# A change to a kernel

A Trainium2 kernel in Tile for eight cores. Each change is traced through the code before it is run; then its result is given, and at the end why.

## The inputs

From the reference program:

~~~python
D_MODEL = 1024
BATCH = 1
SEQ = 256
DEPTH = 2
DEC_BATCH = 1
DEC_SEQ = 2048
PAST_LEN = 128
GRID_W = 64
HEAD_DIM = 64
EPS = 1e-6
NEG = -1e30
NA_HEADS = 8
NA_WIN_H = 8
NA_WIN_W = 16
WB_HEADS = 8
WB_KV_HEADS = 2
WB_WINDOW = 128
WB_BLOCK = 128
T5_BUCKETS = 32
T5_MAX_DIST = 128
MLA_HEADS = 16
MLA_Q_RANK = 256
MLA_KV_RANK = 128
MLA_NOPE = 64
MLA_ROPE = 32
MLA_V = 64
ROPE_THETA = 10000.0
MLA_QBLOCK = 128
NA_W = NA_HEADS * HEAD_DIM
WB_QW = WB_HEADS * HEAD_DIM
WB_KVW = WB_KV_HEADS * HEAD_DIM
EVEN_MIX = NA_W + WB_QW
EVEN_IN = 3 * NA_W + WB_QW + 2 * WB_KVW + EVEN_MIX
ODD_MIX = MLA_HEADS * MLA_V
ODD_IN = MLA_Q_RANK + MLA_KV_RANK + MLA_ROPE + ODD_MIX
N_EVEN = (DEPTH + 1) // 2
N_ODD = DEPTH // 2
kernel_name = "hybrid_natten_swa_mla_encoder"
_drawn_inputs = setup_float32
def setup_float32(seed: int = 0) -> dict:
    key = jax.random.key(0)
    ks = jax.random.split(key, 21)
    D = D_MODEL
    def nrm(k, shape, s):
        return jax.random.normal(k, shape, jnp.float32) * s
    return {
        "x_prompt": nrm(ks[0], (BATCH, SEQ, D), 1.0),
        "x_sample": nrm(ks[1], (DEC_BATCH, DEC_SEQ, D), 1.0),
        "c_prompt": nrm(ks[2], (BATCH, D), 1.0),
        "c_sample": nrm(ks[3], (DEC_BATCH, D), 1.0),
        "ada_w": nrm(ks[4], (DEPTH, D, 3 * D), 0.5 * D ** -0.5),
        "ada_b": nrm(ks[5], (DEPTH, 3 * D), 0.02),
        "norm_g": 1.0 + nrm(ks[6], (DEPTH, D), 0.02),
        "t5_bias": nrm(ks[7], (T5_BUCKETS, WB_HEADS), 0.1),
        "ev_w_in": nrm(ks[8], (N_EVEN, D, EVEN_IN), D ** -0.5),
        "na_rpb": nrm(ks[9], (N_EVEN, NA_HEADS, 2 * NA_WIN_H - 1, 2 * NA_WIN_W - 1), 0.1),
        "wb_sink": nrm(ks[10], (N_EVEN, WB_HEADS), 0.5),
        "ev_w_out": nrm(ks[11], (N_EVEN, EVEN_MIX, D), EVEN_MIX ** -0.5),
        "mla_w_in": nrm(ks[12], (N_ODD, D, ODD_IN), D ** -0.5),
        "mla_q_norm": 1.0 + nrm(ks[13], (N_ODD, MLA_Q_RANK), 0.02),
        "mla_w_qb": nrm(ks[14], (N_ODD, MLA_Q_RANK, MLA_HEADS * (MLA_NOPE + MLA_ROPE)), MLA_Q_RANK ** -0.5),
        "mla_kv_norm": 1.0 + nrm(ks[15], (N_ODD, MLA_KV_RANK), 0.02),
        "mla_w_kvb": nrm(ks[16], (N_ODD, MLA_KV_RANK, MLA_HEADS * (MLA_NOPE + MLA_V)), MLA_KV_RANK ** -0.5),
        "mla_w_out": nrm(ks[17], (N_ODD, ODD_MIX, D), ODD_MIX ** -0.5),
        "final_g": 1.0 + nrm(ks[18], (D,), 0.02),
    }
def setup_float32(seed=0):
    import zlib
    import numpy as np
    out = dict(_drawn_inputs(seed))
    spreads = {}
    factors = {'ada_b': 6.11,
     'norm_g': 8.0,
     't5_bias': 8.0,
     'na_rpb': 8.0,
     'wb_sink': 8.0,
     'mla_q_norm': 8.0,
     'mla_kv_norm': 8.0,
     'final_g': 2.9}
    for name, (base, spread) in spreads.items():
        noise = np.random.default_rng([zlib.crc32(name.encode()), seed]).standard_normal(out[name].shape)
        drawn = base * np.exp(spread * noise) if base else spread * noise
        out[name] = __import__('jax').numpy.asarray(drawn.astype(out[name].dtype))
    for name, factor in factors.items():
        out[name] = (out[name] * factor).astype(out[name].dtype)
    return out
def setup_inputs():
    return {k: jnp.asarray(v).astype(jnp.bfloat16) for k, v in setup_float32(0).items()}
~~~

## The kernel

This version passes the check below. Parts that the changes do not touch are left out, as marked.

~~~python
import numpy as np
import ml_dtypes
from contextlib import ExitStack
from concourse import bass, mybir
from concourse.bass import MemoryType
BF = mybir.dt.bfloat16
F16 = mybir.dt.float16
F32 = mybir.dt.float32
F32R = mybir.dt.float32r
AF = mybir.ActivationFunctionType
ALU = mybir.AluOpType
AX = mybir.AxisListType
ALL = [list(range(8))]
CORES = ("core_a", "core_b", "hbm")
NEG = -1e30
EPS = 1e-6
T = 288
def input_shard_spec():
    return {
        "x_sample": (None, CORES, None),
        "x_prompt": (None, CORES, None),
        "ada_w": (None, None, CORES),
        "ada_b": (None, CORES),
        "na_rpb": (None, CORES, None, None),
        "t5_bias": (None, CORES),
        "wb_sink": (None, CORES),
    }
def t5_bucket(rel):
    nb = 16
    ret = (rel > 0).astype(np.int32) * nb
    n = np.abs(rel)
    large = 8 + (np.log(np.maximum(n, 1) / 8) / np.log(128 / 8) * 8).astype(np.int32)
    large = np.minimum(large, nb - 1)
    return ret + np.where(n < 8, n, large)
def rope_tab():
    inv = 1.0 / (10000.0 ** (np.arange(0, 32, 2, dtype=np.float32) / np.float32(32)))
    ang = np.arange(2048, dtype=np.float32)[:, None] * inv.astype(np.float32)[None, :]
    c, s = np.cos(ang).T.astype(np.float32), np.sin(ang).T.astype(np.float32)
    cc = np.concatenate([c, c], 0)
    ss = np.concatenate([-s, s], 0)
    return np.concatenate([cc, ss, cc, ss], 0)
def kernel(tc, ins, outs):
# ... lines 43 to 45 left out
    def coll(dsts, issue, wait_total=None):
        with tc.collective(replica_groups=ALL, shared_outs=dsts, sems=1) as cc:
            (recv,) = cc.sems
            n = issue(cc, recv)
            cc.wait_inc(recv, n, acquire=dsts)
    def a2a(pairs):
        def issue(cc, recv):
            n = 0
            for d, s in pairs:
                n += cc.remote_dma_broadcast_einops(d, s, remote_sem=recv, rearrange="R p S f -> S p R f")
            return n
        coll([d for d, _ in pairs], issue)
    def ag(pairs):
        def issue(cc, recv):
            n = 0
            for d, s in pairs:
                n += cc.remote_dma_broadcast_einops(d, s, remote_sem=recv, repeat="R p f -> S p R f")
            return n
        coll([d for d, _ in pairs], issue)
    cp = st.enter_context(tc.sbuf_pool(name="const", bufs=1, side="left"))
    dr = st.enter_context(tc.tile_pool(name="dram", bufs=1, space=MemoryType.DRAM))
    eye = np.eye(128, dtype=np.float32)
    E = mybir.EngineType
    MAN = {E.PE, E.Activation, E.DVE, E.Pool}
    idb = cp.tile([128, 128], BF, name="idb")
    id16 = cp.tile([128, 128], F16, name="id16")
    id32r = cp.tile([128, 128], F32R, name="id32r")
    ones_r = cp.tile([128, 128], F32R, name="ones_r")
    eps = cp.tile([128, 1], F32, name="eps")
    half = cp.tile([128, 4], F32, name="half")
    junk1 = cp.tile([128, 1], F32, name="junk1")
    xT = cp.tile([128, 8, T], BF, name="xT")
    x1T = cp.tile([128, 8, T], F32, name="x1T")
    vec = cp.tile([128, 33], F32, name="vec")
    csr = cp.tile([128, 2, 2, 8], F16, name="csr")
    mods = [cp.tile([128, 8, 6], F32, name=f"mod{l}") for l in range(2)]
    gsv = cp.tile([128, 2, 2, 8], F32, name="gsv")
    gtv = cp.tile([128, 2, 2, 8], F32, name="gtv")
    def mod_view(l):
        return mods[l][:].rearrange("p r (j s) -> p s (r j)", s=2)
    def shift(l, s, k):
        return mods[l][:, k // 3, (k % 3) * 2 + s:(k % 3) * 2 + s + 1]
    nc.vector.memset(eps[:], EPS)
    nc.vector.memset(half[:], -0.5)
    nc.vector.memset(ones_r[:].bitcast(F32), 1.0)
    nc.scalar.activation(junk1[:], eps[:], AF.Tanh)
    t5c = cp.tile([33, 1], BF, name="t5c")
# ... lines 93 to 95 left out
    sg0 = w0.tile([128, 8, T], F16, name="sg0")
    oTs = [w0.tile([128, 8, 128 + 32 * x], F16, name=f"oTs{x}") for x in range(2)]
    oTd = [w0.tile([128, 8, 128 + 32 * x], F16, name=f"oTd{x}") for x in range(2)]
    og0 = [w0.tile([128, 8, 128 + 32 * x], F16, name=f"og0{x}") for x in range(2)]
    l0 = ExitStack()
    wp = l0.enter_context(tc.sbuf_pool(name="l0", bufs=1, side="left"))
    dq_s = wp.tile([128, 8, 256], F32R, name="dq_s")
    dq_p = wp.tile([128, 8, 32], F32R, name="dq_p")
    dn_s = wp.tile([128, 8, 256], F32R, name="dn_s")
    dn_p = wp.tile([128, 8, 32], F32R, name="dn_p")
    dw_s = wp.tile([128, 8, 256], F32R, name="dw_s")
    dw_p = wp.tile([128, 8, 32], F32R, name="dw_p")
    TT = wp.tile([128, 14, 64], F32, name="TT")
    TTi = wp.tile([128, 8, 64], F32, name="TTi")
    T5 = wp.tile([128, 384], F32, name="T5")
    nsink = wp.tile([128, 1], F32, name="nsink")
    sinkc = wp.tile([128, 1], F32, name="sinkc")
    wg = wp.tile([128, 8, 1024], BF, name="wg")
    vna = wp.tile([128, 18, 65], F16, name="vna")
    vod = wp.tile([128, 16, 65], F16, name="vod")
    vwb = wp.tile([128, 18, 65], F16, name="vwb")
    es = wp.tile([128, 9, 2, 2], F32, name="es")
    tg0 = wp.tile([128, T], F32, name="tg0")
    h16 = wp.tile([128, 8, T], F16, name="h16")
    def mod_mm(l, ada, pm):
        for j in range(3):
            for k in range(8):
                nc.tensor.matmul(pm[:, j, :], ada[:, k, 128 * j:128 * j + 128],
                                 csr[:, :, :, k].rearrange("p a s -> p (a s)"), start=(k == 0), stop=(k == 7))
    def mod_send(l, pm, pool):
        mt = pool.tile([128, 3, 2], F32, name=f"mt{l}")
        ms = pool.tile([128, 3, 2], F32, name=f"ms{l}")
        nc.vector.tensor_tensor(out=mt[:], in0=pm[:, :, 2:4], in1=vec[:, 24 + 3 * l:27 + 3 * l].unsqueeze(2).to_broadcast([128, 3, 2]), op=ALU.add)
        nc.vector.tensor_tensor(out=ms[:], in0=pm[:, :, 0:2], in1=mt[:], op=ALU.add)
        ag([(mods[l][:], ms[:].rearrange("p j s -> p (j s)"))])
    def mod_vecs(l):
        nc.vector.scalar_tensor_tensor(out=gsv[:, l], in0=mod_view(l)[:, :, 8:16], scalar=1.0,
                                       in1=vec[:, 8 * l:8 + 8 * l].unsqueeze(1).to_broadcast([128, 2, 8]), op0=ALU.add, op1=ALU.mult)
    def mod_gate(l):
        nc.vector.tensor_scalar(out=gtv[:, l], in0=mod_view(l)[:, :, 16:24], scalar1=0.5, scalar2=None, op0=ALU.mult)
    NG = 3
    def gate_mm(j, pg):
        for k in range(8):
            for a in range(2):
                nc.tensor.matmul(pg[64 * a:64 * a + 64, :], wg[:, k, 512 * a + 64 * j:512 * a + 64 * j + 64], h16[:, k, :], start=(k == 0), stop=(k == 7))
    def gate_act(j, pg, pool):
        tg = tg0
        nc.scalar.activation(tg[:], pg[:], AF.Tanh, scale=0.5)
        nc.vector.scalar_tensor_tensor(out=sg0[:, j, :], in0=tg[:], scalar=1.0, in1=pg[:], op0=ALU.add, op1=ALU.mult)
    with ExitStack() as s1:
        p1 = s1.enter_context(tc.sbuf_pool(name="p1", bufs=1, side="right"))
        ps = s1.enter_context(tc.psum_pool(name="ps1", bufs=1))
        pkc = p1.tile([16, 128], BF, name="pkc")
        pk = p1.tile([33, 128], BF, name="pk")
        ada0 = p1.tile([128, 8, 384], BF, name="ada0", tag="snd", bufs=2)
        xs = p1.tile([128, 3, 1024], BF, name="xs", tag="snd", bufs=2)
# ... lines 152 to 167 left out
        bnd = p1.tile([31, 128], BF, name="bnd")
# ... lines 169 to 171 left out
        cmask = p1.tile([128, 64], F32, name="cmask")
        rT = p1.tile([31, 15], BF, name="rT")
        t5b = p1.tile([33, 128], BF, name="t5b")
# ... lines 175 to 178 left out
        ohs = p1.tile([33, 512], BF, name="ohs")
        nc.gpsimd.dma_start(out=sinkc[:], in_=ins["wb_sink"][0:1, 0:1].to_broadcast([128, 1]))
        stgs = {}
        def load(key, lo, hold=False):
            t = stgs[key] = p1.tile([128, 8, 256], BF, name="stg", tag="stg", bufs=4)
            if hold:
                nc.vector.memset(t[:, 0, 0:1], 0.0)
            nc.sync.dma_start(out=t[:], in_=wsrc[:, :, lo:lo + 256])
        def conv(key, parts, eng="vvsp"):
            t = stgs.pop(key)
            for src, dst in parts:
                for i, e in enumerate(eng):
                    ks = slice(2 * i, 2 * i + 2)
                    o, s = dst[:, ks], t[:, ks, src].rearrange("p k (h d) -> p k h d", d=64)
                    if e == "v":
                        nc.vector.tensor_copy(o, s)
                    elif e == "s":
                        nc.scalar.copy(o, s)
                    else:
                        nc.gpsimd.tensor_copy(o, s)
        wr_wb = p1.tile([128, 8, 2, 128], F32R, name="wr_wb")
        wr = {}
        def wr_new(key):
            wr[key] = p1.tile([128, 8, 4, 128], F32R, name="wr", tag="wr", bufs=3)
        pv = ps.tile([128, 64], BF, name="pv")
        nc.tensor.transpose(pv[:, 0:16], pkc[:, :], idb[0:16, 0:16])
        th = p1.tile([128, 16], F32, name="th")
        cs = p1.tile([128, 16], F32, name="cs")
        nc.scalar.activation(th[:], pv[:, 0:16], AF.Tanh, scale=0.5)
        ssq = p1.tile([128, 4], F32, name="ssq")
# ... lines 209 to 222 left out
        def tr(g0, n, early):
            pt = ps.tile([128, 3, T], BF, name="pt", tag="pt", bufs=2)
            pts_.append((g0, n, pt))
            for j in range(n):
                k = g0 + j
                for b in range(3):
                    w = 128 if b < 2 else 32
                    nc.tensor.transpose(pt[:, j, 128 * b:128 * b + w], xs[0:w, b, 128 * k:128 * k + 128], idb[0:w, 0:w])
            if early:
                nc.scalar.copy(xT[:, g0:g0 + n, :], pt[:, 0:n, :])
        tr(0, 3, True)
        tr(3, 3, True)
        pw = ps.tile([128, 64], BF, name="pw", tag="pv")
        nc.tensor.transpose(pw[:, 0:33], pk[:, :], idb[0:33, 0:33])
        rs = p1.tile([128, 4], F32, name="rs")
# ... lines 238 to 240 left out
        pm = ps.tile([128, 3, 4], F32, name="pm")
# ... lines 242 to 246 left out
        pR = ps.tile([128, T], F32, name="pR")
# ... lines 248 to 250 left out
        R = jnk[:, 1024:1024 + T]
# ... lines 252 to 261 left out
        xn = p1.tile([128, 8, T], F32, name="xn")
        for g0, n, pt in list(pts_):
# ... lines 264 to 268 left out
        hT = p1.tile([128, 8, T], F32R, name="hT")
# ... lines 270 to 293 left out
        def proj(wt, i):
            pp = ps.tile([128, T], F32, name="pp", tag="pp", bufs=3)
            for k in range(8):
                nc.tensor.matmul(pp[:], wt[:, k, i, :], hT[:, k, :], start=(k == 0), stop=(k == 7))
            return pp
        sw = p1.tile([128, 8, T], F32R, name="sw", tag="snd", bufs=2)
        for g in range(2):
            pp = proj(wr_wb, g)
            for j in range(4):
                if j % 2:
                    nc.vector.tensor_copy(sw[:, 4 * g + j, :], pp[:])
                else:
                    nc.scalar.copy(sw[:, 4 * g + j, :], pp[:])
        a2a([(dw_s[:], sw[:, :, 0:256]), (dw_p[:], sw[:, :, 256:T])])
        wr_new("q0")
        conv("q0", [(slice(0, 256), wr["q0"][:, :, :, 0:64])])
        conv("b0", [(slice(0, 256), wr["q0"][:, :, :, 64:128])])
        sn = p1.tile([128, 8, T], F32R, name="sn", tag="snd", bufs=2)
        for h in range(8):
            pp = proj(wr[f"n{h // 4}"], h % 4)
            if h % 2:
                nc.vector.tensor_copy(sn[:, h, :], pp[:])
            else:
                nc.scalar.copy(sn[:, h, :], pp[:])
            if h == 4:
                wr_new("q1")
                conv("q1", [(slice(0, 256), wr["q1"][:, :, :, 0:64])])
            if h == 5:
                conv("b1", [(slice(0, 256), wr["q1"][:, :, :, 64:128])])
        a2a([(dn_s[:], sn[:, :, 0:256]), (dn_p[:], sn[:, :, 256:T])])
        def pbm(hf):
            pb = ps.tile([128, 32, 15], F32, name="pb", tag="pt", bufs=2)
            for i in range(32):
                c1 = 32 * hf + i
                for g in range(2):
                    nc.tensor.matmul(pb[64 * g:64 * g + 64, i, :], bnd[:, 63 - c1:127 - c1], rT[:], start=True, stop=True)
            return pb
        def tta(pb, hf):
            for g, d0 in ((0, 1), (1, 0)):
                sl = slice(64 * g, 64 * g + 64)
                nc.vector.tensor_tensor(out=TT[sl, :, 32 * hf:32 * hf + 32], in0=pb[sl, :, d0:d0 + 14].rearrange("p c d -> p d c"),
                                        in1=cmask[sl, 32 * hf:32 * hf + 32].unsqueeze(1).to_broadcast([64, 14, 32]), op=ALU.add)
        sq_ = p1.tile([128, 8, T], F32R, name="sqq", tag="snd", bufs=2)
        for h in range(8):
            if h == 1:
                nc.vector.tensor_copy(t5b[:], t5c[:, 0:1].to_broadcast([33, 128]))
                pt5 = ps.tile([128, 512], F32, name="pt5", tag="pt", bufs=2)
# ... lines 341 to 343 left out
                t5d = dr.tile([128, 512], F32, name="t5d")
# ... lines 345 to 348 left out
            if h in (2, 4):
                tta(pbm(h // 2 - 1), h // 2 - 1)
            pp = proj(wr[f"q{h // 4}"], h % 4)
            if h in (2, 4):
                nc.scalar.mul(sq_[:, h, :], pp[:], 0.125)
            elif h % 2:
                nc.vector.tensor_scalar(out=sq_[:, h, :], in0=pp[:], scalar1=0.125, scalar2=None, op0=ALU.mult)
            else:
                nc.scalar.mul(sq_[:, h, :], pp[:], 0.125)
        a2a([(dq_s[:], sq_[:, :, 0:256]), (dq_p[:], sq_[:, :, 256:T])])
        nc.gpsimd.tensor_copy(TTi[0:64], TT[0:64, 2:10, :])
        nc.gpsimd.tensor_copy(TTi[64:128], TT[64:128, 3:11, :])
        mod_gate(0)
    l1w = st.enter_context(tc.sbuf_pool(name="l1w", bufs=1, side="right", reuse_waits="tile"))
    SC = float(96 ** -0.5)
    ada1 = l1w.tile([128, 8, 384], BF, name="ada1", tag="scr")
    wo0 = l1w.tile([128, 8, 1024], BF, name="wo0", tag="wo")
    win = l1w.tile([128, 8, 1440], BF, name="win")
    winr = l1w.tile([128, 8, 128], BF, name="winr")
    wqo = l1w.tile([128, 2, 2, 64], BF, name="wqo")
    wpe = l1w.tile([128, 2, 128], BF, name="wpe")
    wkv = l1w.tile([128, 2, 128], BF, name="wkv")
    tab = l1w.tile([128, T], F32, name="tab")
    tabq = l1w.tile([128, 2048], F32, name="tabq")
    selq = l1w.tile([128, 128], F16, name="selq")
    sh33 = l1w.tile([128, 8, 33], F16, name="sh33")
    brow = l1w.tile([33, 512], F32R, name="brow")
    ek = l1w.tile([33, 2, 128], F32R, name="ek")
    rinv = [l1w.tile([33, 128 + 32 * x], F32R, name=f"rinv{x}") for x in range(2)]
    rin2 = [l1w.tile([33, 128 + 32 * x], F32R, name=f"rin2{x}") for x in range(2)]
    epl = l1w.tile([128, 1], F32, name="epl")
    summ = l1w.tile([128, 128], F16, name="summ")
    ones16 = l1w.tile([128, 1], F16, name="ones16")
# ... lines 382 to 406 left out
    def out0_mm(x, m, py):
        for r in range(8):
            nc.tensor.matmul(py[:, 0:128 + 32 * x], wo0[:, r, 128 * m:128 * m + 128], og0[x][:, r, :], start=(r == 0), stop=(r == 7))
    def out0_x(x, m, py):
        for s, sl, off in ((0, slice(128 * x, 128 * x + 128), 0), (1, slice(256, T), 128))[0:1 + x]:
            w = sl.stop - sl.start
            nc.vector.scalar_tensor_tensor(out=x1T[:, m, sl], in0=py[:, off:off + w], scalar=gtv[:, 0, s, m:m + 1], in1=xT[:, m, sl], op0=ALU.mult, op1=ALU.add)
    HA, HB = slice(0, 128), slice(128, T)
    xg = [oTs[0], None]
    with ExitStack() as s2:
        s2.callback(l0.close)
        ap_ = s2.enter_context(tc.sbuf_pool(name="a0", bufs=1, side="left"))
        a3 = s2.enter_context(tc.sbuf_pool(name="a3", bufs=3, side="left"))
        pS = s2.enter_context(tc.psum_pool(name="pS", bufs=2))
        pO = s2.enter_context(tc.psum_pool(name="pO", bufs=1))
        s2.enter_context(tc.manual_schedule(engines=MAN))
        for v in (vwb, vna, vod):
            nc.vector.memset(v[:, :, 64:65], 1.0)
        nc.vector.memset(es[:], 0.0)
# ... lines 426 to 433 left out
        def view(s, p):
            return s[:].rearrange("p r f -> p (r f)"), p[:].rearrange("p r f -> p (r f)")
        qs, qp = view(dq_s, dq_p)
        ns, np_ = view(dn_s, dn_p)
        ws, wpv = view(dw_s, dw_p)
        lo, hi = slice(0, 64), slice(64, 128)
        def vtr(dst, src, rows, t0, n, off=0):
            pvv = pS.tile([128, 8, 64], F32R, name="pvv", tag="Sn")
            for i in range(n):
                nc.tensor.transpose(pvv[:, i, :], src[rows, off + 128 * i:off + 128 * i + 128], id32r[rows, rows])
            (nc.scalar.copy if t0 % 16 else nc.vector.tensor_copy)(dst[:, t0:t0 + n, 0:64], pvv[:, 0:n, :])
        def gate0(j):
            pg = pO.tile([128, T], F32, name="pg", tag="misc")
            gate_mm(j, pg)
            gate_act(j, pg, a3)
        vtr(vwb, ws, lo, 0, 8)
        vtr(vwb, ws, lo, 8, 8, 1024)
        gate0(0)
        vtr(vwb, wpv, lo, 16, 2)
        vtr(vna, ns, hi, 0, 8)
        vtr(vna, ns, hi, 8, 8, 1024)
        gate0(1)
        vtr(vod, ns, hi, 0, 8, 64)
        vtr(vod, ns, hi, 8, 7, 1088)
        vtr(vna, np_, hi, 16, 2)
        gate0(2)
        order = [(0, t) for t in range(0, 16, 2)] + [(1, 0), (1, 1)] + [(0, t) for t in range(1, 16, 2)]
        NT = len(order)
        ctx, mnp, Op = {}, {}, {}
        def geom(i):
            pr_, t = order[i]
            rows = 4 if pr_ else 32
            r = 2 * t
            inner = (not pr_) and 4 <= r <= 26
            k0 = 0 if pr_ else max(0, min(r - 4, 24))
            nt = rows // 2
            w0, w1 = max(t - 1, 0), min(t + 2, nt)
            return pr_, t, r, inner, k0, (256 if pr_ else 512), w0, w1
        def qk(i):
            pr_, t, r, inner, k0, nk, w0, w1 = geom(i)
            q, kn, kw = (qp, np_, wpv) if pr_ else (qs, ns, ws)
            Sn = pS.tile([128, 512], F32, name="Sn")
            Sw = pS.tile([128, 512], F32, name="Sw")
            q0 = 128 * t
            nw = 128 * (w1 - w0)
            if inner:
                nc.tensor.matmul(Sn[0:64, :], q[lo, q0:q0 + 64], kn[lo, 64 * k0:64 * k0 + 512], start=True, stop=True)
                nc.tensor.matmul(Sw[:, 0:nw], q[hi, q0:q0 + 128], kw[hi, 128 * w0:128 * w1], start=True, stop=True)
                nc.tensor.matmul(Sn[64:128, :], q[lo, q0 + 64:q0 + 128], kn[lo, 64 * k0 + 64:64 * k0 + 576], start=True, stop=True)
            else:
                nc.tensor.matmul(Sn[:, 0:nk], q[lo, q0:q0 + 128], kn[lo, 64 * k0:64 * k0 + nk], start=True, stop=True)
                nc.tensor.matmul(Sw[:, 0:nw], q[hi, q0:q0 + 128], kw[hi, 128 * w0:128 * w1], start=True, stop=True)
            ctx[i] = [Sn, Sw]
        def soft_v(i):
            pr_, t, r, inner, k0, nk, w0, w1 = geom(i)
            Sn, Sw = ctx[i]
            nw = 128 * (w1 - w0)
            bias = TTi[:] if inner else TT[:, k0 - r + 6:k0 - r + 6 + nk // 64, :]
            sn_ = a3.tile([128, 512], F32, name="sn_", bufs=2)
            sw_ = a3.tile([128, 384], F32, name="sw_", bufs=2)
            if i % 2 == 0:
                mnp[i // 2] = a3.tile([128, 2, 2], F32, name="mn", bufs=4)
            mn = mnp[i // 2][:, i % 2]
            nc.vector.tensor_tensor_reduce(out=sn_[:, 0:nk], in0=Sn[:, 0:nk], in1=bias.rearrange("p a b -> p (a b)"), scale=-1.0, scalar=-NEG,
                                           op0=ALU.add, op1=ALU.min, accum_out=mn[:, 0:1])
            b0 = 128 * (w0 - t + 1)
            nc.vector.tensor_tensor_reduce(out=sw_[:, 0:nw], in0=Sw[:, 0:nw], in1=T5[:, b0:b0 + nw], scale=-1.0, scalar=nsink[:, 0:1],
                                           op0=ALU.add, op1=ALU.min, accum_out=mn[:, 1:2])
            ctx[i] = [sn_, sw_]
        def soft_s(i):
            pr_, t, r, inner, k0, nk, w0, w1 = geom(i)
            sn_, sw_ = ctx[i]
            nw = 128 * (w1 - w0)
            mn = mnp[i // 2][:, i % 2]
            P = a3.tile([128, 7, 128], F16, name="P")
            Pf = P[:].rearrange("p a b -> p (a b)")
            nc.scalar.activation(Pf[:, 0:nk], sn_[:, 0:nk], AF.Exp, scale=-1.0, bias=mn[:, 0:1])
            nc.scalar.activation(Pf[:, 512:512 + nw], sw_[:, 0:nw], AF.Exp, scale=-1.0, bias=mn[:, 1:2])
            if i % 2:
                nc.scalar.activation(es[:, i // 2, :, 1], mnp[i // 2][:, :, 1], AF.Exp, bias=sinkc[:, 0:1])
            ctx[i] = [P]
        def ptr(i):
            pr_, t, r, inner, k0, nk, w0, w1 = geom(i)
            P = ctx[i][0]
            n1, n2 = nk // 128, w1 - w0
            PT = pS.tile([128, 8, 128], F16, name="PT")
            for b in list(range(n1)) + [4 + b for b in range(n2)]:
                nc.tensor.transpose(PT[:, b, :], P[:, b, :], id16[:])
            pts = a3.tile([128, 7, 128], F16, name="pts")
            ctx[i] = [pts, PT]
        def ptc_s(i):
            n2 = 4 + geom(i)[7] - geom(i)[6]
            pts, PT = ctx[i]
            nc.scalar.copy(pts[:, 4:n2, :], PT[:, 4:n2, :])
        def ptc_v(i):
            n1 = geom(i)[5] // 128
            pts, PT = ctx[i]
            nc.vector.tensor_copy(pts[:, 0:n1, :], PT[:, 0:n1, :])
        def pvm(i):
            pr_, t, r, inner, k0, nk, w0, w1 = geom(i)
            pts = ctx.pop(i)[0]
            O = Ov
# ... lines 536 to 546 left out
        Ob = pO.tile([128, 512], F32, name="Ob")
        Ov = Ob[:, 0:260].rearrange("p (x a d) -> p x a d", x=2, a=2)
        OTv = Ob[:, 260:388].bitcast(F16).rearrange("p (x f) -> p x f", x=2)
        def fin_v(pair):
            O = Ov
            dn = a3.tile([128, 2, 2], F32, name="dn")
            nc.vector.tensor_tensor(out=dn[:], in0=O[:, :, :, 64], in1=es[:, pair], op=ALU.add)
            nc.vector.reciprocal(dn[:], dn[:])
            On = On_[pair] = a3.tile([128, 2, 2, 64], F16, name="On")
            nc.vector.tensor_tensor(out=On[:], in0=O[:, :, :, 0:64], in1=dn[:].unsqueeze(3).to_broadcast([128, 2, 2, 64]), op=ALU.mult)
        def fin_t(pair, cpy=nc.scalar.copy):
            On = On_.pop(pair)
            OT = OTv
            for x in range(2):
                nc.tensor.transpose(OT[:, x, :], On[:, x].rearrange("p a b -> p (a b)"), id16[:])
            if pair < 4:
                nc.scalar.copy(oTs[0][:, 2 * pair:2 * pair + 2, :], OT)
            elif pair == 4:
                nc.scalar.copy(oTs[1][:, :, 128:160], OT.rearrange("p a (s f) -> p (a s) f", f=32))
            else:
                cpy(oTs[1][:, 2 * pair - 10:2 * pair - 8, 0:128], OT)
# ... lines 568 to 572 left out
        soft_s(0)
        pgs, tgs = {}, {}
        def gate_a(j, x):
            tgs[x] = a3.tile([128, T], F32, name="tg", bufs=2)
            nc.scalar.activation(tgs[x][:], pgs[x][:], AF.Tanh, scale=0.5)
        def gate_v(j, x):
            nc.vector.scalar_tensor_tensor(out=sg0[:, j, :], in0=tgs.pop(x)[:], scalar=1.0, in1=pgs.pop(x)[:], op0=ALU.add, op1=ALU.mult)
        for i in range(NT):
            ptr(i)
            if i + 1 < NT:
                soft_v(i + 1)
            if i % 2 and i // 2 in pgs:
                gate_a(NG + i // 2, i // 2)
            ptc_s(i)
            if i + 1 < NT:
# ... lines 588 to 592 left out
            ptc_v(i)
            if i % 2 and i // 2 in pgs:
                gate_v(NG + i // 2, i // 2)
            if i % 2 == 0 and NG + i // 2 < 8:
                pg = pgs[i // 2] = pO.tile([128, T], F32, name="pg", tag="misc")
                gate_mm(NG + i // 2, pg)
            if i > 0 and i % 2 == 0:
                fin_v(i // 2 - 1)
            elif i > 2:
                fin_t((i - 3) // 2)
            if i == 1:
                pm1 = pO.tile([128, 3, 4], F32, name="pm1", tag="misc")
# ... lines 605 to 619 left out
            if i in (10, 11, 12, 13):
                if i == 10:
                    pbr = pO.tile([33, 512], F32, name="pbr", tag="misc")
                for k in range(2 * i - 20, 2 * i - 18):
                    nc.tensor.matmul(pbr[:, 0:384], sh33[:, k, :], win[:, k, 0:384], start=(k == 0), stop=False, skip_group_check=True)
                    nc.tensor.matmul(pbr[:, 384:512], sh33[:, k, :], winr[:, k, :], start=False, stop=(k == 7), skip_group_check=True)
            if i == 14:
                nc.scalar.copy(brow[:], pbr[:])
            if i == 15:
                py = pO.tile([128, 4, 128], F32, name="py", tag="misc")
# ... lines 630 to 642 left out
        py = pO.tile([128, 4, 128], F32, name="py", tag="misc")
# ... lines 644 to 653 left out
    with ExitStack() as l1:
        wp = l1.enter_context(tc.sbuf_pool(name="l1", bufs=1, side="left", reuse_waits="tile"))
        sg1 = wp.tile([128, 8, T], F16, name="sg1")
        qs_ = [wp.tile([128, 4, 8, 64], F16, name=f"qs{a}") for a in range(2)]
        qp_ = [wp.tile([128, 8, 32], F16, name=f"qp{a}") for a in range(2)]
        ks_ = [wp.tile([128, 2, 8, 128], F16, name=f"ks{a}") for a in range(2)]
        kp_ = [wp.tile([128, 8, 32], F16, name=f"kp{a}") for a in range(2)]
        kvp = wp.tile([128, 8, 32], F16, name="kvp")
        Vv = wp.tile([128, 18, 2, 65], F16, name="Vv")
        latd = [wp.tile([128, 8, 4, 128 + 32 * x], F16, name=f"latd{x}") for x in range(2)]
        mxs = wp.tile([128, 10, 4, 4], F32, name="mxs")
# ... lines 665 to 670 left out
        NI = len(work)
        def qv(ch, a):
            return (qp_[a][:] if ch[0] == "p" else qs_[a][:, ch[1]]).rearrange("p r f -> p (r f)")
        def kv(ch, a):
            return kp_[a][:].rearrange("p r f -> p (r f)") if ch[0] == "p" else ks_[a][:].rearrange("p x r f -> p (x r f)")
        def pass1(i, h):
            ch, a = work[i]
            q, k = qv(ch, a), kv(ch, a)
            p = ch[0] == "p"
            w = 256 if p else 512
            for t in range(2 if p else 4):
                for x in range(1 if p else 2):
                    pa = pA.tile([128, 512], F32, name="pa", tag="pa")
                    k0 = (2 * h + x) * w
                    nc.tensor.matmul(pa[:, 0:w], q[:, 128 * t:128 * t + 128], k[:, k0:k0 + w], start=True, stop=True)
                    nc.vector.tensor_reduce(out=mxs[:, i, t, 2 * h + x:2 * h + x + 1], in_=pa[:, 0:w], axis=AX.X, op=ALU.max)
                    yield 1
        def run(g):
            for _ in g:
                pass
        N_ = (128, 160)
        COL = (HA, HB)
        SEG = (((0, slice(0, 128), slice(0, 128)),), ((0, slice(0, 128), slice(128, 256)), (1, slice(128, 160), slice(256, T))))
        h1 = [wp.tile([128, 8, n], F16, name=f"h1{x}") for x, n in enumerate(N_)]
        wo1 = l1w.tile([128, 8, 1024], BF, name="wo1", tag="wo")
        def warm(bank, n):
            t = bank("warm")
            for _ in range(n):
                nc.tensor.matmul(t[:], win[:, 0, 0:128], win[:, 0, 0:512], start=True, stop=True)
        def kexp(bank, x, rk, fk, kd):
            shape = list(kd[0].shape)[1:]
            pe_ = bank("pexp")[:, 0:shape[0] * shape[1]].rearrange("p (r f) -> p r f", r=shape[0])
            nc.tensor.matmul(pe_, wkv[:, 0, :], latd[x][:, rk, 2, fk], start=True, stop=True)
            nc.scalar.copy(kd[0][0:64], pe_[0:64])
            nc.vector.tensor_copy(kd[1][64:128], pe_[64:128])
        def qgen(bank, x, fq, qd, tq, pool, late=False):
            r, f = list(qd[0].shape)[1:]
            def b_(name):
                return bank(name)[:, 0:r * f].rearrange("p (r f) -> p r f", r=r)
# ... lines 710 to 712 left out
            tk = pool.tile([128, r, f], F16, name=f"tkq{f}", bufs=1)
# ... lines 714 to 731 left out
        def qgen_c(bank, c, pool, late=False):
            return qgen(bank, c // 2, slice(64 * (c % 2), 64 * (c % 2) + 64), [qs_[a][:, c] for a in range(2)],
                        tabq[:].rearrange("p (r t) -> p r t", t=256)[:, :, 64 * c:64 * c + 64], pool, late)
        def vexp(bank, blocks, v0, act=False):
            nb = len(blocks)
            pe_ = bank("pexp").rearrange("p (b d) -> p b d", b=4)
            for b, l_ in enumerate(blocks):
                nc.tensor.matmul(pe_[:, b, :], l_, wkv[:, 1, :], start=True, stop=True)
            (nc.scalar.copy if act else nc.vector.tensor_copy)(Vv[:, v0:v0 + nb, :, 0:64], pe_[:, 0:nb, :].rearrange("p b (h d) -> p b h d", h=2))
        def ks_d(x, y):
            return [ks_[a][:, x, 4 * y:4 * y + 4, :] for a in range(2)]
        def gate1(bank, x, j):
            n = N_[x]
            pg = bank("pg1")[:, 0:n]
            for k in range(8):
                nc.tensor.matmul(pg, win[:, k, 416 + 128 * j:544 + 128 * j], h1[x][:, k, :], start=(k == 0), stop=(k == 7))
            nc.scalar.activation(sg1[:, j, COL[x]], pg, AF.Silu)
        mms = {}
        def mfin(i, pool):
            mm = mms[i] = pool.tile([128, 4], F16, name="mm", bufs=4)
            if work[i][0][0] == "p":
                nc.vector.tensor_copy(mm[:, 0:2], mxs[:, i, 0:2, 0])
            else:
                nc.vector.tensor_reduce(out=mm[:], in_=mxs[:, i], axis=AX.X, op=ALU.max)
        def mrows(i, bank, cpy=nc.scalar.copy):
            ch, a = work[i]
            q, nt, r0, mm = qv(ch, a), 2 if ch[0] == "p" else 4, mrow[a], mms.pop(i)
            pr_ = bank("pmr")
            for t in range(nt):
                nc.tensor.matmul(pr_[r0:r0 + 1, 128 * t:128 * t + 128], mm[:, t:t + 1], id16[:], start=True, stop=True)
            cpy(q[r0:r0 + 1], pr_[r0:r0 + 1, 0:128 * nt])
        with ExitStack() as s3:
# ... lines 764 to 766 left out
            xg[1] = p3.tile([128, 8, 160], F16, name="xg1")
            with ExitStack() as s3a:
                ps = s3a.enter_context(tc.psum_pool(name="ps3", bufs=2, reuse_waits="tile"))
                s3a.enter_context(tc.manual_schedule(engines=MAN))
                def bank(name):
                    return ps.tile([128, 512], F32, name=name, tag="w")
                def opened(x):
                    n = N_[x]
                    pq[x] = ps.tile([128, 512], F32, name="pq", tag="pq")[:, 0:3 * n].rearrange("p (j f) -> p j f", j=3)
                    pkr[x] = ps.tile([128, 512], F32, name="pkr", tag="pkr")[:, 0:n]
                    prt[x] = ps.tile([128, 512], F32, name="pr", tag="pr")
                def norm_mm(x, k):
                    nc.tensor.matmul(prt[x][:, 0:N_[x]], ones_r[:], sq[x][:, k, :], start=(k == 0), stop=(k == 7))
                def lat_mm(x, k):
                    for j in range(3):
                        nc.tensor.matmul(pq[x][:, j, :], win[:, k, 128 * j:128 * j + 128], xg[x][:, k, :], start=(k == 0 and j == 0), stop=False, skip_group_check=True)
                    nc.tensor.matmul(pkr[x], winr[:, k, :], xg[x][:, k, :], start=(k == 0), stop=False, skip_group_check=True)
                def norm(x):
                    n = N_[x]
                    R1[x] = p3.tile([128, n], F32, name=f"R1{x}")
# ... lines 787 to 792 left out
                    tabR[x] = p3.tile([128, n], F32, name=f"tabR{x}")
# ... lines 794 to 798 left out
                    lat[x] = p3.tile([128, 4, n], F16, name=f"lat{x}")
                    s2t[x] = p3.tile([128, 3, n], F32R, name=f"s2t{x}")
                    nc.scalar.activation(s2t[x][:], pq[x][:], AF.Square)
                    tk = p3b.tile([128, n], F16, name=f"tk{x}", bufs=1)
                    nc.vector.tensor_tensor(out=tk[:], in0=pkr[x], in1=tabR[x][:], op=ALU.mult)
                    pr2 = ps.tile([128, 512], F32, name="pr2", tag="pr")[:, 0:3 * n].rearrange("p (j f) -> p j f", j=3)
# ... lines 805 to 810 left out
                    rs2 = p3b.tile([128, 2, n], F32, name=f"rs2{x}", bufs=1)
# ... lines 812 to 821 left out
                def h1gen(x):
                    n = N_[x]
                    hx = p3.tile([128, 8, n], F32, name=f"hx{x}")
                    nc.gpsimd.tensor_tensor(out=hx[:], in0=xg[x][:], in1=R1[x][:].unsqueeze(1).to_broadcast([128, 8, n]), op=ALU.mult)
                    for s, sl, gl in SEG[x]:
                        w = sl.stop - sl.start
                        nc.gpsimd.tensor_tensor(out=h1[x][:, :, sl], in0=hx[:, :, sl], in1=mod_view(1)[:, s, 0:8].unsqueeze(2).to_broadcast([128, 8, w]), op=ALU.add)
                sq[0] = p3.tile([128, 8, 128], F32R, name="sq10")
# ... lines 830 to 836 left out
                sq[1] = p3.tile([128, 8, 160], F32R, name="sq11")
# ... lines 838 to 869 left out
            pA = l1.enter_context(tc.psum_pool(name="pA", bufs=3, reuse_waits="tile"))
            ps = s3.enter_context(tc.psum_pool(name="ps3b", bufs=4, reuse_waits="tile"))
            s3.enter_context(tc.manual_schedule(engines=MAN))
            def bank(name):
                return ps.tile([128, 512], F32, name=name, tag="w")
            def weave(*gs):
                gs = list(gs)
                while gs:
                    for g in list(gs):
                        if next(g, 0) == 0:
                            gs.remove(g)
            def gates(x):
                for j in range(8):
                    gate1(bank, x, j)
                    yield 1
            def take(g, n):
                for _ in range(n):
                    next(g)
                    yield 1
            def vexps(x):
                for y in range(2):
                    vexp(bank, [latd[x][:, 4 * y + b, 2, 0:128] for b in range(4)], 8 * x + 4 * y, True)
                    yield 1
# ... lines 893 to 910 left out
        with ExitStack() as s4:
# ... lines 912 to 917 left out
            def nkb(i):
                return 2 if work[i][0][0] == "p" else 16
            def qk2(i, kb):
                ch, a = work[i]
                n = 256 if ch[0] == "p" else 512
                sp = pB.tile([128, n], F32, name="sp", tag="sp")
                nc.tensor.matmul(sp[:], kv(ch, a)[:, 128 * kb:128 * kb + 128], qv(ch, a), start=True, stop=True)
                P = Pm[i, kb] = m4.tile([128, 512], F16, name="P")
                nc.scalar.activation(P[:, 0:n], sp[:], AF.Exp)
            def pv(i, kb):
                ch, a = work[i]
                if kb == 0:
                    Ot[i] = pC.tile([128, 512], F32, name="O1", tag="om")[:, 0:260].rearrange("p (t d) -> p t d", d=65)
                P, O = Pm.pop((i, kb)), Ot[i]
                vb = kb + (16 if ch[0] == "p" else 0)
                for t in range(2 if ch[0] == "p" else 4):
                    nc.tensor.matmul(O[:, t, :], P[:, 128 * t:128 * t + 128], Vv[:, vb, a, :], start=(kb == 0 and t == 0), stop=(kb == nkb(i) - 1),
                                     skip_group_check=True)
                if kb == nkb(i) - 1:
                    onorm(i)
            Ons = {}
            def onorm(i):
                ch, a = work[i]
                O = Ot.pop(i)
                nt = 2 if ch[0] == "p" else 4
                if a == 0:
                    Ons[ch] = m2.tile([128, 4, 2, 64], F16, name="On1")
                dn = m2.tile([128, 4], F32, name="dn1")
                nc.vector.reciprocal(dn[:, 0:nt], O[:, 0:nt, 64])
                nc.vector.tensor_tensor(out=Ons[ch][:, 0:nt, a, :], in0=O[:, 0:nt, 0:64], in1=dn[:, 0:nt].unsqueeze(2).to_broadcast([128, nt, 64]), op=ALU.mult)
            def tail(ch, ve=nc.gpsimd):
# ... lines 949 to 954 left out
                OT = pC.tile([128, 1024], F16, name="OT1", tag="om")
                for t in range(nt):
                    nc.tensor.transpose(OT[:, 128 * t:128 * t + 128], On[:, t].rearrange("p a b -> p (a b)"), id16[:])
                osr = m2.tile([128, 8, w], F16, name=f"osr{kind}", bufs=1 if kind == "p" else 2)
                nc.vector.tensor_copy(osr[:].rearrange("p a b -> p (a b)"), OT[:, 0:8 * w])
                ods = m2.tile([128, 8, w], F16, name=f"ods{kind}", bufs=1 if kind == "p" else 2)
                a2a([(ods[:], osr[:])])
                yield 1
                og = m2.tile([128, 8, w], F16, name=f"og{kind}", bufs=1 if kind == "p" else 2)
                ve.tensor_tensor(out=og[:], in0=ods[:], in1=sg1[:, :, fs], op=ALU.mult)
                py = pC.tile([128, 8, 64], F32, name="py1", tag="om")
# ... lines 966 to 970 left out
                x2 = m2.tile([128, 8, w], F32, name=f"x2{kind}", bufs=1 if kind == "p" else 2)
# ... lines 972 to 975 left out
                q2 = m2.tile([128, 8, w], BF, name=f"q2{kind}", bufs=1 if kind == "p" else 2)
                ve.tensor_tensor(out=q2[:], in0=x2[:], in1=x2[:], op=ALU.mult)
                xg = m2.tile([128, 8, w], F16, name=f"xg{kind}", bufs=1 if kind == "p" else 2)
                ve.tensor_tensor(out=xg[:], in0=x2[:], in1=vec[:, 16:24].unsqueeze(2).to_broadcast([128, 8, w]), op=ALU.mult)
                yield 5
                pss = pC.tile([128, 512], F32, name="pss", tag="om")
                for k in range(8):
                    nc.tensor.matmul(pss[0:w, 0:1], q2[:, k, :], ones16[:], start=(k == 0), stop=(k == 7))
                rs_ = m2.tile([128, 2], F32, name="rs_")
# ... lines 985 to 987 left out
                pf = pC.tile([128, 1024], F16, name="pf", tag="om")
                for k in range(8):
                    nc.tensor.transpose(pf[0:w, 128 * k:128 * k + 128], xg[:, k, :], id16[:])
                fin = m2.tile([w, 1024], BF, name=f"fin{kind}", tag="fin")
                nc.vector.tensor_scalar(out=fin[:], in0=pf[0:w, :], scalar1=rs_[0:w, 1:2], scalar2=None, op0=ALU.mult)
                fd = m2.tile([w, 8, 1024], BF, name=f"fd{kind}", tag="fd", bufs=1)
# ... lines 994 to 999 left out
            def last_tail(ch):
# ... lines 1001 to 1003 left out
                OT = pC.tile([128, 1024], F16, name="OT1", tag="om")
                for t in range(4):
                    nc.tensor.transpose(OT[:, 128 * t:128 * t + 128], On[:, t].rearrange("p a b -> p (a b)"), id16[:])
                osr = m2.tile([128, 8, w], F16, name="osrs")
                nc.scalar.copy(osr[:, 0:4].rearrange("p a b -> p (a b)"), OT[:, 0:4 * w])
                nc.vector.tensor_copy(osr[:, 4:8].rearrange("p a b -> p (a b)"), OT[:, 4 * w:8 * w])
                ods = m2.tile([128, 8, w], F16, name="odss")
# ... lines 1011 to 1013 left out
                og = m2.tile([128, 8, w], F16, name="ogs")
                nc.vector.tensor_tensor(out=og[:], in0=ods[:], in1=sg1[:, :, fs], op=ALU.mult)
                py = pC.tile([128, 8, 64], F32, name="py1", tag="om")
                x2 = m2.tile([128, 8, w], F32, name="x2s")
                q2 = m2.tile([128, 8, w], BF, name="q2s")
                xg = m2.tile([128, 8, w], F16, name="xgs")
                pss = pC.tile([128, 512], F32, name="pss", tag="om")
                pf = pB.tile([128, 1024], F16, name="pf", tag="sp")
                def after(m):
                    nc.tensor.matmul(pss[0:w, 0:1], q2[:, m, :], ones16[:], start=(m == 0), stop=(m == 7))
                    nc.tensor.transpose(pf[0:w, 128 * m:128 * m + 128], xg[:, m, :], id16[:])
# ... lines 1025 to 1034 left out
                rs_ = m2.tile([128, 2], F32, name="rs_")
                nc.scalar.activation(rs_[0:w, 1:2], pss[0:w, 0:1], AF.Abs_reciprocal_sqrt, scale=1.0 / 1024, bias=eps[0:w, 0:1])
                fin = m2.tile([w, 1024], BF, name="fins", tag="fin")
                nc.vector.tensor_scalar(out=fin[:, 0:512], in0=pf[0:w, 0:512], scalar1=rs_[0:w, 1:2], scalar2=None, op0=ALU.mult)
                nc.scalar.mul(fin[:, 512:1024], pf[0:w, 512:1024], rs_[0:w, 1:2])
                fd = m2.tile([w, 8, 1024], BF, name="fds", tag="fd", bufs=1)
                ag([(fd[:], fin[:])])
                nc.sync.dma_start(out=outs[1][0, :, :].rearrange("(r i) n -> i r n", r=8)[64 * c:64 * c + 64], in_=fd[:])
            def stream():
                for j in range(3, NI):
                    for h in range(2):
                        for x in pass1(j, h):
                            yield 1
                    mfin(j, m2)
                    late.append((cur[0] + 2, j))
            steps = [(2, kb) for kb in range(16)] + [(0, 0), (0, 1), (1, 0), (1, 1)] + [(i, kb) for i in range(3, NI) for kb in range(16)]
            def fbank(name):
                return pC.tile([128, 512], F32, name=name, tag="om")
# ... lines 1053 to 1108 left out
~~~

## The check

Each version is built for the chip and then run in the instruction-level simulator with its race detector on. The run must end, and the outputs must be finite and agree with the reference within bounds. A version can fail by a data race, a semaphore race, a deadlock, NaN or inf, wrong values, a read of memory that it has not written, or a refusal by the build. The simulator fills memory that was never written with NaN and refuses most reads of bytes that still belong to an earlier tile. Tile gives a tile its slot at its first write; tiles of one tag take their slots in the order in which the code first writes them, while other ready work may be reordered; a deadlock over slots is found when the kernel is built.

## Change 1, to the kernel above

~~~diff
--- before.py
+++ after.py
@@ -133,7 +133,7 @@
                                        in1=vec[:, 8 * l:8 + 8 * l].unsqueeze(1).to_broadcast([128, 2, 8]), op0=ALU.add, op1=ALU.mult)
     def mod_gate(l):
         nc.vector.tensor_scalar(out=gtv[:, l], in0=mod_view(l)[:, :, 16:24], scalar1=0.5, scalar2=None, op0=ALU.mult)
-    NG = 3
+    NG = 2
     def gate_mm(j, pg):
         for k in range(8):
             for a in range(2):
@@ -142,6 +142,12 @@
         tg = tg0
         nc.scalar.activation(tg[:], pg[:], AF.Tanh, scale=0.5)
         nc.vector.scalar_tensor_tensor(out=sg0[:, j, :], in0=tg[:], scalar=1.0, in1=pg[:], op0=ALU.add, op1=ALU.mult)
+    def view(s, p):
+        return s[:].rearrange("p r f -> p (r f)"), p[:].rearrange("p r f -> p (r f)")
+    qs, qp = view(dq_s, dq_p)
+    ns, np_ = view(dn_s, dn_p)
+    ws, wpv = view(dw_s, dw_p)
+    lo, hi = slice(0, 64), slice(64, 128)
     with ExitStack() as s1:
         p1 = s1.enter_context(tc.sbuf_pool(name="p1", bufs=1, side="right"))
         ps = s1.enter_context(tc.psum_pool(name="ps1", bufs=1))
@@ -359,6 +365,27 @@
         nc.gpsimd.tensor_copy(TTi[0:64], TT[0:64, 2:10, :])
         nc.gpsimd.tensor_copy(TTi[64:128], TT[64:128, 3:11, :])
         mod_gate(0)
+        for v in (vwb, vna, vod):
+            nc.vector.memset(v[:, :, 64:65], 1.0)
+        nc.vector.memset(es[:], 0.0)
+        def vtr(dst, src, rows, t0, n, off=0):
+            pvv = ps.tile([128, 8, 64], F32R, name="pvv", tag="pt", bufs=2)
+            for i in range(n):
+                nc.tensor.transpose(pvv[:, i, :], src[rows, off + 128 * i:off + 128 * i + 128], id32r[rows, rows])
+            (nc.scalar.copy if t0 % 16 else nc.vector.tensor_copy)(dst[:, t0:t0 + n, 0:64], pvv[:, 0:n, :])
+        pgs = [ps.tile([128, T], F32, name="pg", tag="pp", bufs=3) for j in range(NG)]
+        vtr(vwb, ws, lo, 0, 8)
+        gate_mm(0, pgs[0])
+        vtr(vwb, ws, lo, 8, 8, 1024)
+        vtr(vna, ns, hi, 0, 8)
+        gate_mm(1, pgs[1])
+        vtr(vna, ns, hi, 8, 8, 1024)
+        vtr(vod, ns, hi, 0, 8, 64)
+        gate_act(0, pgs[0], p1)
+        vtr(vod, ns, hi, 8, 7, 1088)
+        vtr(vwb, wpv, lo, 16, 2)
+        vtr(vna, np_, hi, 16, 2)
+        gate_act(1, pgs[1], p1)
     l1w = st.enter_context(tc.sbuf_pool(name="l1w", bufs=1, side="right", reuse_waits="tile"))
     SC = float(96 ** -0.5)
     ada1 = l1w.tile([128, 8, 384], BF, name="ada1", tag="scr")
@@ -420,9 +447,6 @@
         pS = s2.enter_context(tc.psum_pool(name="pS", bufs=2))
         pO = s2.enter_context(tc.psum_pool(name="pO", bufs=1))
         s2.enter_context(tc.manual_schedule(engines=MAN))
-        for v in (vwb, vna, vod):
-            nc.vector.memset(v[:, :, 64:65], 1.0)
-        nc.vector.memset(es[:], 0.0)
         nc.gpsimd.memset(ones16[:], 1.0)
         nc.gpsimd.memset(sh33[:], 0.0)
         for x in range(2):
@@ -431,32 +455,6 @@
         nc.gpsimd.memset(ek[:, 0].bitcast(F32), 256 * EPS)
         nc.gpsimd.memset(ek[:, 1].bitcast(F32), 128 * EPS)
         nc.gpsimd.memset(epl[:], EPS / 256)
-        def view(s, p):
-            return s[:].rearrange("p r f -> p (r f)"), p[:].rearrange("p r f -> p (r f)")
-        qs, qp = view(dq_s, dq_p)
-        ns, np_ = view(dn_s, dn_p)
-        ws, wpv = view(dw_s, dw_p)
-        lo, hi = slice(0, 64), slice(64, 128)
-        def vtr(dst, src, rows, t0, n, off=0):
-            pvv = pS.tile([128, 8, 64], F32R, name="pvv", tag="Sn")
-            for i in range(n):
-                nc.tensor.transpose(pvv[:, i, :], src[rows, off + 128 * i:off + 128 * i + 128], id32r[rows, rows])
-            (nc.scalar.copy if t0 % 16 else nc.vector.tensor_copy)(dst[:, t0:t0 + n, 0:64], pvv[:, 0:n, :])
-        def gate0(j):
-            pg = pO.tile([128, T], F32, name="pg", tag="misc")
-            gate_mm(j, pg)
-            gate_act(j, pg, a3)
-        vtr(vwb, ws, lo, 0, 8)
-        vtr(vwb, ws, lo, 8, 8, 1024)
-        gate0(0)
-        vtr(vwb, wpv, lo, 16, 2)
-        vtr(vna, ns, hi, 0, 8)
-        vtr(vna, ns, hi, 8, 8, 1024)
-        gate0(1)
-        vtr(vod, ns, hi, 0, 8, 64)
-        vtr(vod, ns, hi, 8, 7, 1088)
-        vtr(vna, np_, hi, 16, 2)
-        gate0(2)
         order = [(0, t) for t in range(0, 16, 2)] + [(1, 0), (1, 1)] + [(0, t) for t in range(1, 16, 2)]
         NT = len(order)
         ctx, mnp, Op = {}, {}, {}
@@ -617,10 +615,10 @@
                 nc.vector.tensor_copy(gtv[:, 1], mod_view(1)[:, :, 16:24])
                 for s_ in range(2):
                     nc.vector.tensor_copy(sh33[:, :, 32 * s_], mod_view(1)[:, s_, 0:8])
-            if i in (10, 11, 12, 13):
-                if i == 10:
+            if i in (11, 12, 13):
+                if i == 11:
                     pbr = pO.tile([33, 512], F32, name="pbr", tag="misc")
-                for k in range(2 * i - 20, 2 * i - 18):
+                for k in range(3 * i - 33, min(3 * i - 30, 8)):
                     nc.tensor.matmul(pbr[:, 0:384], sh33[:, k, :], win[:, k, 0:384], start=(k == 0), stop=False, skip_group_check=True)
                     nc.tensor.matmul(pbr[:, 384:512], sh33[:, k, :], winr[:, k, :], start=False, stop=(k == 7), skip_group_check=True)
             if i == 14:
~~~

### Trace

**Step 1. The diff, hunk by hunk.**
- `NG = 2`: the gate columns done before the attention loop fall from three to two; the loop indices `NG + i // 2` move.
- `view`, `qs/qp`, `ns/np_`, `ws/wpv`, `lo/hi` move ahead of `s1`. They form views only.
- End of `s1`: gains the memsets of `vwb`, `vna`, `vod`, `es`; `vtr` on tag `pt` (2 slots); two gate tiles on tag `pp` (3 slots); eight `vtr` calls and two gates.
- `s2`: loses the same memsets, views, `vtr`, `gate0` and its calls.
- The `pbr` product starts at `i == 11` and does up to three `k` per trip, on tag `misc` (one slot).

**Step 2. Names and views.** Are `dq_s[:]` and the others legal before any write to them? A view is an address expression on a tile already made. The first data writes are `a2a([(dw_s[:], ...), (dw_p[:], ...)])`, then `dn`, then `dq`, and each precedes the new `vtr` reads in code. `load(key, lo, hold=False)` has its own parameter `lo`, so the outer slice survives. Printed `s1` lines bind `sn`, `sw`, `sq_`, `wr`, but none of `ns`, `ws`, `qs`, `hi`. `vtr` takes `ps` at call time, which is the `ps1` pool; the later rebinding of `ps` happens after the last call. The later `pgs, tgs = {}, {}` replaces the list after its use.

**Step 3. PSUM space in `ps1`.** `pv` takes 1 bank (`pw` shares it), `pt` 2, `pm` 1, `pR` 1 and `pp` 3: eight banks. A `pvv` is 8 × 64 × 4 = 2048 bytes, exactly one bank, like `pt5`. A `pg` is 288 × 4 = 1152 bytes, the same as `pp`. No tag or slot is added, so the printed total stays eight.

**Step 4. Slots of `pt` and `pp`.** Could the two open gate tiles block the `vtr` calls? They use different tags. On `pp`, the last `proj` tile is that of `h == 7`; then come `pgs[0]` and `pgs[1]`, two of three slots. Each frees after its `gate_act`, and no later tile of the tag exists. On `pt`, the order is `pt`, `pt`, `pt5`, `pb`, `pb` among the printed lines, then eight `pvv`. The third `pvv` waits for the copy of an earlier one, which needs that tile's transposes and its destination. No edge points back, so no slot cycle forms.

**Step 5. The transposes.** First call: `ws[lo, 0:128]` is 64 partitions by 128 columns, the output is 128 by 64, the identity `id32r[lo, lo]`. Last long call: `vod, ns, hi, 8, 7, 1088` ends at 1088 + 896 = 1984, within 2048. `vtr(vwb, wpv, lo, 16, 2)` ends at 256 of 256. Destinations: tiles 0–7, 8–15 and 16–17 of `vwb` and `vna`, 0–14 of `vod`, as in the removed set. These are F32R on both sides, and a copy casts to F16.

`lo` and `hi` are different row tiles. The Trainium skill's PSUM page warns that TensorE writes from different row tiles into one bank at the same time collide. Here each `pvv` uses one row half only, and a slot passes to the next `pvv` only after the copy has read it, which follows its transposes. Two live tiles have different banks. That answers the collision question.

**Step 6. Who writes what is read.** `dw_s`, `dn_s`, `dw_p` and `dn_p` arrive through `cc.wait_inc(recv, n, acquire=dsts)` in collectives earlier in the code, so the reads on TensorE have a tracked writer. Can the earlier wait starve a peer? Every core runs one program, and each receive depends on sends that depend only on earlier instructions. The graph is acyclic.

`id32r` has no printed writer. `h16` and `wg` have none either, and their reads have moved ahead of lines 382 to 406. `h16` is the layer's normalised input; its printed candidate source `hT` lives in `p1` and ends with `s1`, which puts its making inside `s1`. The `wg` load and the `id32r` fill lie in left-out lines and are not guessed at. No printed line places them after the new reads. The old readers stood in `s2`; the `s2` opening memsets seen through the diff concern `ones16`, `sh33`, `ek` and `epl`.

**Step 7. The two early gates.** `gate_mm(0, pgs[0])` writes partitions 0–63 and 64–127 as separate column halves; `first_mm` clears per quadrant, by the PSUM page, so neither half clears the other. `gate_act` ignores its pool argument and uses `tg0`, one buffer. The second Tanh write follows the first `scalar_tensor_tensor` read through tile dependencies. `sg0[:, 0]` and `sg0[:, 1]` are written. VectorE has a single PSUM input there (`pg`); `tg` is in SBUF. Legal.

**Step 8. Memsets.** `v[:, :, 64:65]` and `es` are VectorE writes to SBUF, in tiles of pool `l0` which stays open through `s2`. Column 64 is disjoint from the `vtr` copies to 0:64. `es` is zeroed before the `soft_s` writes. The removed lines took no explicit waits with them.

**Step 9. Loop gates with `NG = 2`.** The condition is `NG + i // 2 < 8`. At `i = 0`, j = 2; at `i = 4`, j = 4; at `i = 10`, j = 7; at `i = 12`, 2 + 6 = 8 stops. The consuming trips use `NG + i // 2` again: `i = 1` gives 2, `i = 11` gives 7. With 0 and 1 done early, all eight columns are covered once.

**Step 10. The `misc` slot.** At `i = 1`, `gate_a` and `gate_v` release `pg` before `pm1`, as the order in the loop body shows. At `i = 10`, the new `pg` takes the slot; an old `pbr` there would have been blocked. At `i = 11`, `gate_a(7, 5)` and `gate_v(7, 5)` are emitted before `pbr`. With manual order on PE, ACT and DVE, the first `pbr` matmul waits for instructions ahead of it in code, so no loop arises. `brow` reads at 14, and `py` takes the slot at 15.

**Step 11. The `pbr` sum.** `i = 11`: range(0, 3). `i = 12`: range(3, 6). `i = 13`: range(6, min(9, 8)) = 6, 7. Eight terms, `start` at 0 and `stop` at 7. The second matmul uses `start=False` in the same bank; the first of `k = 0` cleared its bits, so its first write overwrites. Its inputs `sh33` and `win` are only read later than before.

**Step 12. The later `sg0[:, 7]`.** Its write moves from trip 9 to trip 11. `fin_t(3)` completes `oTs[0]` at `i = 9`, so its exchange can be issued from then on; a product emitted at trip 9 or 10 would read column 7 unwritten. The printed consumer is `out0_mm`, whose tile `py` is made at `i == 15`. Nothing printed shows an early product, so this remains the main open risk, without a finding.

**Step 13. Weighing.** No fault is shown: slots, banks, spans and sums agree. The riskiest new access is TensorE reading `dw_s` and `dn_s` inside `s1`; `cc.wait_inc(recv, n, acquire=dsts)` closes it. The unseen place of the `og0` product would give a read of unwritten memory, ranked second, along with the unseen loads of `wg` and `id32r`. The forecast is a pass.

Verdict before the run: it passes the check (chance of passing: 72 in 100).

### Result

The version passed the check.

## Why change 1 passed

A near version deadlocked:

~~~text
concourse.bass_interp.DeadlockException: Deadlock detected!
Tile pbr_1459 (needed by I-1460, InstMatmult from kernel.py::623) is waiting for a slot of tag 'misc' of pool 'pO' (bufs=1); all of that tag's slots are held by pg_1437.
If the tiles on a line above must be live at the same time, raise bufs= for their tag or give some of them another tag.
Core 0, ins I-1461, InstMatmult from kernel.py::624 deadlocked waiting for instruction I-1460, InstMatmult from kernel.py::623 to start in instruction I-1461
Core 0, ins I-1462, InstMatmult from kernel.py::623 deadlocked waiting for instruction I-1461, InstMatmult from kernel.py::624 to start in instruction I-1462
[cut]
~~~

From that version to this one:

~~~diff
--- before.py
+++ after.py
@@ -374,18 +374,17 @@
                 nc.tensor.transpose(pvv[:, i, :], src[rows, off + 128 * i:off + 128 * i + 128], id32r[rows, rows])
             (nc.scalar.copy if t0 % 16 else nc.vector.tensor_copy)(dst[:, t0:t0 + n, 0:64], pvv[:, 0:n, :])
-        def gate0(j):
-            pg = ps.tile([128, T], F32, name="pg", tag="pp", bufs=3)
-            gate_mm(j, pg)
-            gate_act(j, pg, p1)
+        pgs = [ps.tile([128, T], F32, name="pg", tag="pp", bufs=3) for j in range(NG)]
         vtr(vwb, ws, lo, 0, 8)
+        gate_mm(0, pgs[0])
         vtr(vwb, ws, lo, 8, 8, 1024)
+        vtr(vna, ns, hi, 0, 8)
+        gate_mm(1, pgs[1])
+        vtr(vna, ns, hi, 8, 8, 1024)
+        vtr(vod, ns, hi, 0, 8, 64)
+        gate_act(0, pgs[0], p1)
+        vtr(vod, ns, hi, 8, 7, 1088)
         vtr(vwb, wpv, lo, 16, 2)
-        gate0(0)
-        vtr(vna, ns, hi, 0, 8)
-        vtr(vna, ns, hi, 8, 8, 1024)
-        gate0(1)
-        vtr(vod, ns, hi, 0, 8, 64)
-        vtr(vod, ns, hi, 8, 7, 1088)
         vtr(vna, np_, hi, 16, 2)
+        gate_act(1, pgs[1], p1)
     l1w = st.enter_context(tc.sbuf_pool(name="l1w", bufs=1, side="right", reuse_waits="tile"))
     SC = float(96 ** -0.5)
@@ -617,8 +616,8 @@
                 for s_ in range(2):
                     nc.vector.tensor_copy(sh33[:, :, 32 * s_], mod_view(1)[:, s_, 0:8])
-            if i in (10, 11, 12, 13):
-                if i == 10:
+            if i in (11, 12, 13):
+                if i == 11:
                     pbr = pO.tile([33, 512], F32, name="pbr", tag="misc")
-                for k in range(2 * i - 20, 2 * i - 18):
+                for k in range(3 * i - 33, min(3 * i - 30, 8)):
                     nc.tensor.matmul(pbr[:, 0:384], sh33[:, k, :], win[:, k, 0:384], start=(k == 0), stop=False, skip_group_check=True)
                     nc.tensor.matmul(pbr[:, 384:512], sh33[:, k, :], winr[:, k, :], start=False, stop=(k == 7), skip_group_check=True)
~~~

The most likely place to break was tag `misc` of pool `pO`, which has one slot. With `NG = 2`, `if i % 2 == 0 and NG + i // 2 < 8:` still holds at i = 10 (2 + 5 = 7), so a `pg` takes the slot there. Its last reader is `gate_v(NG + i // 2, i // 2)` at i = 11. The line that keeps it right is `if i == 11:`: `pbr` is made in that trip after `gate_v`.

The near version opened `pbr` at i = 10, behind that `pg`. The message says so: `pbr_1459` waits for `misc` (bufs=1), held by `pg_1437`. Under `tc.manual_schedule(engines=MAN)` the likely cycle is: `pbr`'s first matmul waits on `gate_v` at i = 11; DVE reaches that only after `ptc_v(11)`, which needs `ptr(11)`; that is queued on PE behind the matmul. The cut message does not print the gate end.

With `NG = 3` the passing kernel is protected because the last gate is made at i = 8 and read at i = 9, so i = 10 has no `pg`. The rule comes from the code and the message: a tile cannot take a slot whose release stands behind its own first write in fixed order. That version gives no program, so nothing reaches a chip.

The trace in hindsight. Step 10 decided it: it places `gate_v(7, 5)` ahead of `pbr` at i = 11 and states that "an old `pbr` there would have been blocked", which the near version's message confirms.

Step 11 is false in "only read later than before". Only k = 0, 1 and 3 move, from trips 10, 10 and 11 to 11, 11 and 12; k = 2, 4, 5, 6 and 7 stay in trips 11, 12, 12, 13 and 13. None is earlier, so its conclusion stands.

Steps 6 and 12 rested on left-out lines. The pass settles, for the simulator, the doubts over `wg`, `h16`, `id32r` and the product into `og0`. It shows no second fault; chip behaviour was not run.

To carry over. When a change shifts the trips in which tiles of a one-slot tag are made under a manual schedule, list every tile of that tag trip by trip, and check that each one's last reader is issued before the next one's first write.
